# A change to a kernel

A Trainium2 kernel in raw Bass. Each change is traced through the code before it is run; then its result is given, and at the end why.

## The inputs

From the reference program:

~~~python
D_MODEL = 1024
BATCH = 1
SEQ = 256
DEPTH = 2
DEC_BATCH = 8
DEC_SEQ = 4
PAST_LEN = 1024
PAGE_SIZE = 128
N_EVEN = (DEPTH + 1) // 2
N_ODD = DEPTH // 2
HD_A = 64
D_A = D_MODEL // 2
H_A = D_A // HD_A
MOBA_BLOCK = 256
MOBA_TOPK = 3
Q_CHUNK = 16
N_BUCKETS = 32
MAX_DISTANCE = 128
C_CONV = D_MODEL // 2
CONV_W = 31
D_IN_EVEN = 3 * D_A + 2 * C_CONV
D_MIX_EVEN = D_A + C_CONV
D_GM = D_MODEL
GM_CHUNK = 128
G_C = 8
CG = D_GM // G_C
N_MEM = 256
H_X = 4
HD_X = D_MODEL // H_X
N_EXPERTS = 16
N_GROUPS = 4
EPG = N_EXPERTS // N_GROUPS
TOP_K = 2
D_FF = 512
ALPHA = (2 * DEPTH) ** 0.25
BETA = (8 * DEPTH) ** -0.25
LN_EPS = 1e-5
kernel_name = 'hybrid_moba_conv_gmlp_moe_decoder_step'
~~~

The reference program's inputs, by name, type and shape:

~~~text
x_prompt: float32 [1, 256, 1024]
x_sample: float32 [8, 4, 1024]
cache_k: float32 [1, 80, 128, 8, 64]
cache_v: float32 [1, 80, 128, 8, 64]
state_conv: float32 [1, 8, 30, 512]
cache_mem_k: float32 [2, 8, 256, 4, 256]
cache_mem_v: float32 [2, 8, 256, 4, 256]
page_table: int32 [8, 8]
mem_prompt: float32 [1, 256, 1024]
rel_bias: float32 [32, 8]
w_in_even: float32 [1, 1024, 2560]
conv_w: float32 [1, 31, 512]
conv_b: float32 [1, 512]
conv_ln_g: float32 [1, 512]
conv_ln_b: float32 [1, 512]
w_out_even: float32 [1, 1024, 1024]
w_in_odd: float32 [1, 1024, 2048]
sgu_ln_g: float32 [1, 1024]
sgu_ln_b: float32 [1, 1024]
sgu_w: float32 [1, 8, 128, 128]
sgu_b: float32 [1, 8, 128]
w_out_odd: float32 [1, 1024, 1024]
w_xq: float32 [2, 1024, 1024]
w_xkv: float32 [2, 1024, 2048]
w_xo: float32 [2, 1024, 1024]
w_router: float32 [1024, 16]
router_bias: float32 [16]
w_exp_gate: float32 [2, 16, 1024, 512]
w_exp_up: float32 [2, 16, 1024, 512]
w_exp_down: float32 [2, 16, 512, 1024]
ln_g: float32 [2, 3, 1024]
ln_b: float32 [2, 3, 1024]
~~~

## The kernel

This version passes the check below. Parts that the changes do not touch are left out, as marked.

~~~python
from contextlib import ExitStack
import numpy as np
import concourse.bass as bass
from concourse import mybir
ALU = mybir.AluOpType
ACT = mybir.ActivationFunctionType
X = mybir.AxisListType.X
F32 = mybir.dt.float32
I32 = mybir.dt.int32
BF16 = mybir.dt.bfloat16
P = 128
D = 1024
SEQ = 256
DB, DS = 8, 4
NTOK = SEQ + DB * DS
S0 = SEQ
DEPTH = 2
# ... lines 18 to 22 left out
NB_BUCKET, MAXDIST = 32, 128
NMEM, HX, HDX = 256, 4, 256
NE, NG, EPG, DFF = 16, 4, 4, 512
FT = D // P
ALPHA = (2 * DEPTH) ** 0.25
EPS = 1e-5
# ... lines 29 to 35 left out
NACC = 4
C_ID, C_OWN, C_IDX, C_FIRST, C_TRI = 0, 128, 192, 196, 200
C_BEFORE, C_ONCE, C_LIMIT, C_PLACE, C_BLOCK, C_REP, C_SEQ, C_DEAL = 216, 344, 392, 400, 416, 448, 480, 512
NCONST = 524
CAP = 32
NCHUNK = NE + (2 * NTOK - NE) // CAP
NROW = CAP * NCHUNK
# ... lines 43 to 48 left out
def bucket(n):
    n = np.maximum(n, 0)
    half = NB_BUCKET // 2
# ... lines 52 to 58 left out
    row = np.arange(P)
# ... lines 60 to 202 left out
def build(nc, x_prompt, x_sample, cache_k, cache_v, state_conv, cache_mem_k, cache_mem_v, page_table,
# ... lines 204 to 209 left out
    UIDX = {u: i for i, u in enumerate(units)}
    tiles = tile_order()
# ... lines 212 to 219 left out
    with ExitStack() as ctx:
        def sb(name, shape, dt=F32):
            return ctx.enter_context(nc.sbuf_tensor(name, shape, dt))
        def sem(name):
            return ctx.enter_context(nc.semaphore(name))
# ... lines 225 to 231 left out
        arena = sb("arena", [P, 17408])
        cst = sb("cst", [P, NCONST])
# ... lines 234 to 242 left out
        acc = ctx.enter_context(nc.psum_tensor("acc", [P, NACC, 512], F32))
        psS = ctx.enter_context(nc.psum_tensor("psS", [P, 2, 512], F32))
        psN = ctx.enter_context(nc.psum_tensor("psN", [P, 512], F32))
        psV = ctx.enter_context(nc.psum_tensor("psV", [P, 512], F32))
        def view(off, *shape):
            n = int(np.prod(shape))
            v = arena[:, off:off + n]
            if len(shape) == 2:
                return v.rearrange("p (a b) -> p a b", b=shape[1])
            if len(shape) == 3:
                return v.rearrange("p (a b c) -> p a b c", b=shape[1], c=shape[2])
            return v
        def flat(t, a, b):
            return t.rearrange("p f m -> p (f m)")[:, 0:a * b].rearrange("p (a b) -> p a b", b=b)
        ident = cst[:, C_ID:C_ID + P]
# ... lines 258 to 262 left out
        BIAS = view(4096, 8, 384)
# ... lines 264 to 276 left out
        PTP = view(16248, 2, 384)
# ... lines 278 to 293 left out
        PX = view(8192, 8, 256)
        XPT = view(10240, 2, 512)
# ... lines 296 to 299 left out
        YA = view(3072, 3, 1024)
        YB_OF = [view(8192, 3, 1024), view(12800, 3, 1024)]
# ... lines 302 to 308 left out
        ROW = view(11760, 2, 3)
        WT = view(11766, 2, 3)
        IDX = arena[:, 11772:11778].bitcast(I32).rearrange("p (a b) -> p a b", b=3)
        LASTF = view(11778, 1)
        SPARE = arena[0:1, 11779:11780]
# ... lines 314 to 319 stand in the diff
        LOGITS, TOKEN_VAR, SHIFT = psS[:, 0, 0:3 * NE], psS[:, 0, 80:83], psS[:, 0, 64:80]
        ones = view(11904, P)
        OVER = view(12032, NE, NFURTHER)
        PAIR = view(12272, 6, CAP)
        SLOTNO = view(12464, CAP)
        KEY, PLACED = view(12496, NE), view(12512, NE)
        HEAVIER = view(12528, NE - FIXED)
        ORDER, ORDERI = view(12560, NE), arena[:, 12576:12576 + NE].bitcast(I32)
# ... lines 328 to 349 left out
        rows_of = [P, P, DB * DS]
        def dram(name, *shape):
            return nc.dram_tensor(name, shape, F32, kind="Internal").ap()
        by_slot = dram("by_slot", NROW, D)
# ... lines 354 to 396 left out
        mem_in = [sem(f"mem_in{l}") for l in range(DEPTH)]
# ... lines 398 to 415 left out
        gate_up_used = sem("gate_up_used")
        down_used = sem("down_used")
        gathered = [sem(f"gathered{t}") for t in range(3)]
        gathered_first = [sem(f"gathered_first{t}") for t in range(3)]
        var_ready = sem("token_var_ready")
        sd_ready = sem("token_sd_ready")
# ... lines 422 to 427 stand in the diff
            def __init__(self, tag):
                self.match = sem(f"{tag}_match")
                self.picked = sem(f"{tag}_picked")
                self.seq = sem(f"{tag}_next_slots")
# ... lines 432 to 440 left out
                self.down = sem(f"{tag}_down")
                self.y = sem(f"{tag}_y")
                self.stored = sem(f"{tag}_y_stored")
        chunks = [Chunks(f"chunk{l}") for l in range(DEPTH)]
        def matrix_done(sp, j, n):
            sp.wait_ge((gate_up_used, gate_up_used, down_used)[j], n)
# ... lines 447 to 451 left out
        out_rest = sem("out_rest")
# ... lines 453 to 485 left out
        PLACE, turn, at = [], list(range(SLOTS)), 0
        for k in units:
# ... lines 488 to 491 left out
            if k[2] == 0:
                turn = [turn[(at + j) % SLOTS] for j in range(SLOTS)]
                if k[1] + 1 < DEPTH:
# ... lines 495 to 498 left out
            if k[2] == 3 * NE - 1:
                turn = sorted(turn, key=lambda r: max(n for n in range(len(PLACE)) if PLACE[n] == r))
                at = 0
# ... lines 502 to 508 stand in the diff
            total[PLACE[n]] += 16 * (8 if k[0] in "KV" else 4 if k[0][:3] == "mem" else 1)
            LANDED.append(total[PLACE[n]])
        def arrived(eng, u, more=0):
# ... lines 512 to 514 left out
        def sums_to(source):
            return 6 * NORMS.index(source)
# ... lines 517 to 539 left out
        def slot_free(sp, u):
            if BEFORE[u] is None or units[BEFORE[u]][:2] != units[u][:2]:
                if PLACE[u] == WIDE:
                    full(sp, f"xtok{units[u][1]}", 5)
                elif PLACE[u] == MIXQ:
                    sp.wait_ge(router_full, units[u][1] + 1)
                elif PLACE[u] >= SLOTS:
                    full(sp, *(("memT1", 3) if units[u][1] + 1 < DEPTH else ("mktok1", 3)))
                if PLACE[u] in (ARENA_B, ARENA_C):
                    sp.wait_ge(out_mem, 32 * (units[u][1] + 1))
# ... lines 550 to 554 left out
            elif k[0] in ("V", "memV"):
                sp.wait_ge(values_used, 4 * k[1] + k[2] + 1 if k[0] == "V" else 8 + 4 * k[1] + 2 * k[2] + k[3] + 1)
# ... lines 557 to 560 left out
        def _(sp):
            sp.dma_start(xtok[:, 0:2, :], x_prompt[0].rearrange("(t p) d -> p t d", p=P)).then_inc(in_x, 16)
            sp.dma_start(xtok[0:32, 2, :], x_sample.rearrange("b s d -> (b s) d")).then_inc(in_x, 16)
            sp.dma_start(pages[:, :], page_table.rearrange("(a b) n -> a (b n)", a=1)).then_inc(in_pages, 16)
            def mat(w, n):
                return w[:, 512 * n:512 * n + 512].rearrange("(k p) n -> p k n", p=P)
            def load(u, dst8):
                kind = units[u]
                s = unit_in[PLACE[u]]
                if kind[0] in "KV":
                    cache = cache_k if kind[0] == "K" else cache_v
                    _, g, c = kind
                    for b4 in range(4):
                        for t in range(2):
                            at = (4 * g + b4) * NPAGE + 2 * c + t
                            page = sp.value_load(pages[0:1, at:at + 1], min_val=0, max_val=NPHYS - 1)
                            sp.dma_start(dst8[:, 2 * b4 + t, :],
                                         cache[0, bass.ds(page, 1)].rearrange("a t h d -> (a t) (h d)")).then_inc(s, 16)
                    return
                if kind[0] == "memK":
                    _, l, g, h = kind
                    d4 = slot(u).rearrange("p (b t n) -> p b t n", b=4, t=2)
                    for b4 in range(4):
                        rows = cache_mem_k[l, 4 * g + b4].rearrange("(t p) h d -> p t (h d)", p=P)
                        sp.dma_start(d4[:, b4], rows[:, :, 512 * h:512 * h + 512]).then_inc(s, 16)
                    return
                if kind[0] == "memV":
                    _, l, g, t = kind
                    d4 = slot(u).rearrange("p (b n) -> p b n", b=4)
                    for b4 in range(4):
                        rows = cache_mem_v[l, 4 * g + b4].rearrange("(t p) h d -> p t (h d)", p=P)
                        sp.dma_start(d4[:, b4], rows[:, t, :]).then_inc(s, 16)
# ... lines 593 to 601 left out
                sp.dma_start(dst8, src).then_inc(s, 16)
            u = 0
            while u < len(units):
                if units[u] == ("K", 0, 0):
                    sp.wait_ge(in_pages, 16)
                if u == UIDX["V", 0, 0] + SLOTS:
                    sp.wait_ge(kt_read, KSTEPS)
                    sp.dma_start(memtok[0], mem_prompt[0].rearrange("(t p) d -> p t d", p=P)).then_inc(mem_in[0], 16)
# ... lines 610 to 615 left out
                def experts_in(i, first, n):
                    for j in range(3 * n):
# ... lines 618 to 626 left out
                        if j % 3 < 2:
                            sp.dma_start(slot(at), w[l, bass.ds(e, 1)].rearrange("a (p k) n -> p (a k n)", k=8))\
                              .then_inc(unit_in[PLACE[at]], 16)
                        else:
                            sp.dma_start(slot(at).rearrange("p (h n) -> p h n", h=2),
                                         w[l, bass.ds(e, 1)].rearrange("a (h p j) n -> p (a h) (j n)", h=2, j=2))\
                              .then_inc(unit_in[PLACE[at]], 16)
                experts_in(0, True, FIXED)
                sp.wait_ge(steps_ready, l + 1)
# ... lines 636 to 641 stand in the diff
                return pe.matmul(out, lhsT, rhs, start=first, stop=last)
            def project(stage, u, rhs, j0, ready=None, cols=NTOK, order=tuple(range(8))):
                W = slot(u).rearrange("p (k n) -> p k n", k=8)
                arrived(pe, u)
# ... lines 646 to 659 left out
            def mean_of(stage, source, tiles):
                bank_free(pe, stage, 0)
                m = ACC(stage, 0)[:, 0:NTOK]
                pe.wait_ge(tiles_summed, sums_to(source) + 6)
# ... lines 664 to 666 left out
            def var_of(stage, source, squares, count):
                bank_free(pe, stage, 0)
                m = ACC(stage, 0)[:, 0:NTOK]
                if source in DIRECT:
                    pe.wait_ge(squares_summed, square_sums_to(source) + 2)
# ... lines 672 to 676 left out
                else:
                    pe.wait_ge(squares_summed, square_sums_to(source) + 4)
# ... lines 679 to 873 left out
            def memory_values(l, tiles=range(4)):
                for i in tiles:
                    n, t = i // 2, i % 2
                    u = UIDX["xkv", l, 2 + n]
                    W = slot(u).rearrange("p (k n) -> p k n", k=8)
                    arrived(pe, u)
                    bank_free(pe, f"mv{l}", i)
                    for k in range(8):
                        last = mm(ACC(f"mv{l}", i), memT[l][:, k, P * t:P * t + P], W[:, k, :], k == 0, k == 7)
                    last.then_inc(acc_full, 1)
# ... lines 884 to 1037 left out
            def down(S, c, Wd):
# ... lines 1039 to 1061 left out
            def experts(l):
                for i in range(6):
                    t, half = i // 2, i % 2
# ... lines 1065 to 1142 left out
                if l + 1 < DEPTH:
                    memory_keys(l + 1, (2, 3))
                    memory_values(l + 1, (0, 1))
                    for f in range(8):
                        bank_free(pe, f"xf{l}", f)
                        for t, r in enumerate(rows_of):
                            if f == 0:
# ... lines 1150 to 1155 stand in the diff
                        project("u", UIDX["in_odd", n], xT, 4 * n, lambda k: evacuated(pe, f"xf{l - 1}", k))
                    for n in range(2):
                        project("vv", UIDX["in_odd", 2 + n], xT, 4 * n)
                    mean_of("vmean", "vv", vT)
                    for _ in range(WARM_V):
                        mm(psN[:, 0:64], ones_d[:, :], ones_d[:, 0:64], True, True)
# ... lines 1162 to 1174 left out
                    for i in range(6):
                        t, half = i // 2, i % 2
                        n = P if t < 2 else 32
                        bank_free(pe, "vtok", i)
                        for f in range(4):
                            if i < 2:
                                pe.wait_ge(vn_ready, 4 * half + f + 1)
# ... lines 1182 to 1220 left out
        def common(eng, who):
            copy, scale = copier(eng, who), scaler(eng, who)
# ... lines 1223 to 1270 left out
        def sample_rows(eng, who, g):
# ... lines 1272 to 1274 left out
            for f in range(4):
                for r in range(2):
                    rr = slice(64 * r, 64 * r + 64)
                    h = 2 * f + r
                    ins = copy(mixT[rr, f, S0 + 16 * g:S0 + 16 * g + 16].rearrange("p (b q) -> p b q", b=4),
                               a[rr, f, :, 4 * h:4 * h + 4])
            ins.then_inc(emptied[who], 1)
        def ptpo(eng, who, table, l=None):
            copy = copier(eng, who)
            for s, i in table:
# ... lines 1285 to 1289 left out
                if s == "pt":
                    if i >= 2:
                        full(eng, "po", i // 2 - 1)
                    ins = copy(PTP[:, i % 2, :], a[:, 0:384])
                elif s == "po":
                    ins = copy(mixT[:, i, 0:SEQ], a[:, 0:SEQ])
                elif s == "xpt":
                    if i >= 2:
                        full(eng, f"xpo{l}", i - 2)
                    ins = copy(XPT[:, i % 2, :], a)
                else:
                    ins = copy(mixT[:, 2 * i:2 * i + 2, 0:SEQ], a.rearrange("p (f q) -> p f q", f=2))
                ins.then_inc(emptied[who], 1)
        @block.vector
        def _(dve):
            steps = [0]
            def link(ins):
                steps[0] += 1
                ins.then_inc(dve_step, 1)
                dve.wait_ge(dve_step, steps[0])
            taps = [(w, f, part) for w in range(CW) for f in range(3) for part in range(2)]
            def conv_taps(n):
                for _ in range(min(n, len(taps) - done[0])):
# ... lines 1313 to 1316 left out
                    if w:
                        dve.wait_ge(conv_step, done[0] - 5)
                        ins = dve.scalar_tensor_tensor(out=y, in0=u, scalar=tap, in1=y, op0=ALU.mult, op1=ALU.add)
                    else:
                        ins = dve.tensor_scalar(y, u, tap, cparT[:, f, 31:32], ALU.mult, ALU.add)
# ... lines 1322 to 1367 left out
            for i in range(4):
                full(dve, "dbias", i)
                a = ACC("dbias", i).rearrange("p (m h) -> p h m", h=8)
                ins = dve.tensor_copy(BIAS[:, :, 128 + 64 * i:192 + 64 * i], a)
                if i >= 2:
                    ins = dve.tensor_copy(BIAS[:, :, 64 * i - 128:64 * i - 64], a)
# ... lines 1374 to 1434 left out
            def center(stage, zz, n, done, step):
                full(dve, stage, 0)
                m = ACC(stage, 0)[:, 0:NTOK].unsqueeze(1).to_broadcast([P, step, NTOK])
                for c in range(0, n, step):
                    ins = dve.tensor_tensor(zz[:, c:c + step, :], zz[:, c:c + step, :], m, ALU.subtract)
# ... lines 1440 to 1503 left out
            for l in range(DEPTH):
# ... lines 1505 to 1573 left out
                def mem_rows(g):
                    dve.wait_ge(values_used, 8 + 4 * l + 2 * g + 2)
                    dve.tensor_copy(XPV[:, 1, :], psN[:, :]).then_inc(xpv_ready, 1)
                    for half in range(2):
                        full(dve, f"xpvt{l}{g}", half)
                        a = ACC(f"xpvt{l}{g}", half).rearrange("p (f b c) -> p f b c", f=4, b=4)
                        for f in range(4):
                            h = 2 * half + f // 2
                            ins = dve.tensor_copy(mixT[:, 4 * half + f, S0 + 16 * g:S0 + 16 * g + 16].rearrange("p (b q) -> p b q", b=4),
# ... lines 1583 to 1639 left out
                seq = cst[:, C_SEQ:C_SEQ + CAP].unsqueeze(1).to_broadcast([P, 3, CAP])
# ... lines 1641 to 1674 left out
                dve.tensor_scalar(SLOTNO, cst[:, C_SEQ:C_SEQ + CAP], float(CAP), None, ALU.add).then_inc(S.seq, 1)
                link(dve.tensor_tensor(ROW[:, 1, :], ROW[:, 1, :], ROW[:, 0, :], ALU.subtract))
                def pick(c):
                    dve.wait_ge(S.seq, c)
                    dve.tensor_tensor(PAIR, ROW.rearrange("p a t -> p (a t)").unsqueeze(2).to_broadcast([P, 6, CAP]),
                                      SLOTNO.unsqueeze(1).to_broadcast([P, 6, CAP]), ALU.is_equal).then_inc(S.match, 1)
                    dve.wait_ge(S.match, c + 1)
                    dve.wait_ge(S.fetched, c)
                    dve.tensor_tensor(G, PAIR[:, 0:3, :], PAIR[:, 3:6, :], ALU.add).then_inc(S.picked, 1)
                    dve.tensor_scalar(SLOTNO, SLOTNO, float(CAP), None, ALU.add).then_inc(S.seq, 1)
                def hidden(c):
                    dve.wait_ge(S.silu, c + 1)
                    dve.tensor_tensor(H[64:128, :], SG[64:128, :], psS[64:128, 0, 0:256], ALU.mult).then_inc(S.h, 1)
                def hidden_turned(c):
                    dve.wait_ge(S.turned, c + 1)
                    dve.tensor_copy(HT, psN[:, 0:256].rearrange("p (j m) -> p j m", j=2)[:, :, 64:128]).then_inc(S.ht, 1)
                def rows_out(c):
                    dve.wait_ge(S.down, c + 1)
                    for q in range(4):
                        last = dve.tensor_copy(YS[:, 256 * q:256 * q + 256], psV[32 * q:32 * q + 32, 0:256])
                    last.then_inc(S.y, 1)
                pick(1)
                hidden(0)
                pick(2)
                pairs = STEPS.rearrange("p (e j) -> p e j", j=2)
                link(dve.tensor_tensor(SLOT_OF, PLACED.unsqueeze(1).to_broadcast([P, NE, NE]),
                                       cst[:, C_SEQ:C_SEQ + NE].unsqueeze(2).to_broadcast([P, NE, NE]), ALU.is_equal))
                for n, what in enumerate((MORE, BASE, cst[:, C_SEQ:C_SEQ + NE])):
# ... lines 1703 to 1708 stand in the diff
                dve.tensor_copy(IDX, ROW).then_inc(slots_ready, 1)
                dve.wait_ge(steps_ready, l + 1)
                last = dve.value_load(LASTI[0:1, 0:1], min_val=NE - 1, max_val=NCHUNK - 1)
                hidden_turned(0)
                pick(3)
                hidden(1)
                rows_out(0)
                link(dve.tensor_tensor(tmp, sc, top, ALU.mult))
                link(dve.tensor_reduce(mx, tmp.rearrange("p (t e) -> p t e", t=3), X, ALU.add))
                link(dve.reciprocal(mx, mx))
                link(dve.tensor_tensor(COMB, tmp.rearrange("p (t e) -> p t e", t=3),
                                       mx.unsqueeze(2).to_broadcast([P, 3, NE]), ALU.mult))
                for nth in range(2):
                    link(dve.tensor_tensor(PICK, POS, ROW[:, nth, :].unsqueeze(2).to_broadcast([P, 3, NE]), ALU.is_equal))
                    link(dve.scalar_tensor_tensor(out=PICK, in0=PICK, scalar=1.0 / ALPHA, in1=COMB,
# ... lines 1724 to 1751 stand in the diff
                def z_scale(t):
                    r = rows_of[t]
                    dve.wait_ge(sd_ready, 3 * l + t + 1)
# ... lines 1755 to 1783 stand in the diff
            act.dma_start(cst[:, :], const).then_inc(in_const, 16)
            cm["x"]()
            cm["q"]()
            cm["k"]()
            cm["v"]()
            for i in range(4):
                full(act, "g", i)
                act.activation(zT[:, i, :], ACC("g", i)[:, 0:NTOK], ACT.Sigmoid).then_inc(emptied["s"], 1)
            cm["state"]()
            for i in range(2):
                full(act, "sbias", i)
                act.activation(SBIAS[:, 512 * i:512 * i + 512], ACC("sbias", i), ACT.Copy).then_inc(emptied["s"], 1)
# ... lines 1796 to 1800 left out
            def prompt_exp(h):
                for t in range(2):
                    r = slice(0, 128) if t == 0 else slice(128, 384)
                    act.activation(SALL[:, h, r], SALL[:, h, r], ACT.Exp, bias=st[:, 16 + 8 * t + h:17 + 8 * t + h],
                                   accum_out=st[:, 32 + 8 * t + h:33 + 8 * t + h]).then_inc(exp_done, 1)
# ... lines 1806 to 1812 left out
            def sample_softmax(g):
                act.wait_ge(negmax, 2 + g)
                for j in range(5):
                    r = slice(MOBA * j, MOBA * j + MOBA) if j < 4 else slice(PAST, PAST + 32)
                    act.activation(SS[:, r], SS[:, r], ACT.Exp, bias=st[:, 88 + j:89 + j],
                                   accum_out=st[:, 96 + j:97 + j]).then_inc(exp_done, 1)
            def weighted_values(g):
                act.wait_ge(smp_out, g + 1)
                act.activation(PV, psV[:, :], ACT.Copy).then_inc(smp_read, 1)
# ... lines 1822 to 1842 left out
            def memory_values(l, tiles):
                for i in tiles:
                    full(act, f"mv{l}", i)
                    act.activation(mvtok[l][:, i % 2, 512 * (i // 2):512 * (i // 2) + 512], ACC(f"mv{l}", i), ACT.Copy)\
                        .then_inc(emptied["s"], 1)
# ... lines 1848 to 1853 left out
            for f in range(4):
                act.wait_ge(scl_c, f + 1)
                act.activation(mixT[:, 4 + f, :], mixT[:, 4 + f, :], ACT.Silu, bias=cparT[:, f, 33:34],
                               scale=cparT[:, f, 32:33]).then_inc(cv_ready, 1)
# ... lines 1858 to 1877 left out
            def norm_rows(l, t):
                r = rows_of[t]
                act.wait_ge(norm_ready, 3 * l + t + 1)
                act.activation(YA[0:r, t, :], YA[0:r, t, :], ACT.Identity, bias=NM[0:r, t:t + 1],
                               scale=RS[0:r, t:t + 1]).then_inc(normed, 1)
            for l in range(DEPTH):
# ... lines 1884 to 1908 left out
                for h in range(4):
                    act.wait_ge(negmax, nm + h + 1)
                    for t in range(2):
                        ins = act.activation(PX[:, 2 * h + t, :], ACC(f"xs{l}", h)[:, 256 * t:256 * t + 256], ACT.Exp,
                                             bias=st[:, 16 + 2 * h + t:17 + 2 * h + t],
                                             accum_out=st[:, 32 + 2 * h + t:33 + 2 * h + t])
# ... lines 1915 to 1917 left out
                def mem_softmax(g):
                    act.wait_ge(negmax, nm + 4 + g + 1)
                    act.activation(XP[:, g, :], psS[:, g, 0:256], ACT.Exp, bias=st[:, 65 + g:66 + g],
                                   accum_out=st[:, 68 + g:69 + g]).then_inc(exp_done, 1)
                def mem_rows(g):
                    act.wait_ge(values_used, 8 + 4 * l + 2 * g + 2)
                    act.activation(XPV[:, 0, :], psV[:, :], ACT.Copy).then_inc(xpv_ready, 1)
# ... lines 1925 to 1931 left out
                act.wait_ge(out_rest, 16 * (5, 6)[l])
# ... lines 1933 to 1935 left out
                act.activation(SD, VE, ACT.Sqrt).then_inc(router_sd, 1)
# ... lines 1937 to 1949 left out
                def split(c):
                    act.wait_ge(S.fetched, c + 1)
                    act.activation(XR, psS[:, 1, 0:256], ACT.Copy).then_inc(S.split, 1)
# ... lines 1953 to 1957 left out
                def silu(c):
                    act.wait_ge(S.gate_up, c + 1)
                    act.activation(SG[64:128, :], psS[0:64, 0, 0:256], ACT.Silu).then_inc(S.silu, 1)
# ... lines 1961 to 1966 left out
                last = act.value_load(LASTI[0:1, 0:1], min_val=NE - 1, max_val=NCHUNK - 1)
                with act.Fori(0, last) as c:
                    split(c + 2)
                    act.wait_ge(S.h, c + 1)
                    silu(c + 1)
                    take(c + 2)
# ... lines 1973 to 1991 stand in the diff
            pool.dma_start(prow[6:12, :], ln_b.rearrange("l k d -> (l k) d")).then_inc(in_rows, 16)
            pool.dma_start(prow[12:13, :], sgu_ln_g).then_inc(in_rows, 16)
            pool.dma_start(prow[13:14, :], sgu_ln_b).then_inc(in_rows, 16)
            pool.dma_start(crow[0:31, :], conv_w[0]).then_inc(in_rows, 16)
            for i, w in enumerate((conv_b, conv_ln_g, conv_ln_b)):
# ... lines 1997 to 2012 left out
            pool.dma_start(new_v_prompt[0].rearrange(kv, p=P), vtok[:, 0:2, :]).then_inc(out_rest, 16)
            pool.dma_start(new_v_sample[0].rearrange("b s h d -> (b s) (h d)"), vtok[0:32, 2, :]).then_inc(out_rest, 16)
            pool.dma_start(new_conv_sample[0, :, 0:26, :], state_conv[0, :, 4:30, :]).then_inc(out_rest, 16)
# ... lines 2016 to 2020 left out
            pool.dma_start(new_conv_prompt[0, 0], cnew[0:30, 0, :]).then_inc(out_rest, 16)
            pool.dma_start(new_conv_sample[0, :, 26:30, :], cnew[0:32, 1, :]).then_inc(out_rest, 16)
# ... lines 2023 to 2039 left out
            for l in range(DEPTH):
                if l:
                    evacuated(pool, "vtok", 4), evacuated(pool, "vtok", 5)
                    pool.dma_start(new_gmlp_v[0].rearrange("b s d -> (b s) d"), gvtok[0:32, 2, :]).then_inc(out_rest, 16)
                if l == 0:
# ... lines 2045 to 2048 left out
                    for n in range(NXT):
                        r = min(P, NROW - P * n)
                        pool.dma_start(by_slot[P * n:P * n + r], NOUGHT[0:r]).then_inc(slots_zero, 16)
# ... lines 2052 to 2055 left out
                pool.dma_start(new_mem_v[l, 0].rearrange("(t p) h d -> p t (h d)", p=P), mvtok[l]).then_inc(out_mem, 16)
                pool.dma_start(new_mem_k[l, 0].rearrange("(t p) h d -> p t (h d)", p=P), mktok[l]).then_inc(out_mem, 16)
                for i in range(6):
                    evacuated(pool, f"xtok{l}", i)
# ... lines 2060 to 2087 stand in the diff
                    pool.dma_start(BSG, sgu_b.rearrange("a g t -> a (g t)").to_broadcast([P, D])
                                   .rearrange("p (g t) -> p g t", g=8)).then_inc(g_in, 16)
                    pool.dma_start(W4, sgu_w[0, :, 0:4, 0:4].rearrange("g t s -> t g s")).then_inc(g_in, 16)
                    pool.wait_ge(g_in, 48)
# ... lines 2092 to 2103 stand in the diff
        'mem_prompt', 'rel_bias', 'w_in_even', 'conv_w', 'conv_b', 'conv_ln_g', 'conv_ln_b', 'w_out_even',
        'w_in_odd', 'sgu_ln_g', 'sgu_ln_b', 'sgu_w', 'sgu_b', 'w_out_odd', 'w_xq', 'w_xkv', 'w_xo',
        'w_router', 'router_bias', 'w_exp_gate', 'w_exp_up', 'w_exp_down', 'ln_g', 'ln_b']
_OUTS = [(1, SEQ, D), (DB, DS, D), (1, 1, SEQ, HA, HD), (1, 1, SEQ, HA, HD), (1, DB, DS, HA, HD), (1, DB, DS, HA, HD),
         (1, 1, CW - 1, CC), (1, DB, CW - 1, CC), (DEPTH, 1, NMEM, HX, HDX), (DEPTH, 1, NMEM, HX, HDX),
         (1, DB, DS, D)]
# ... lines 2110 to 2126 left out
~~~

## The check

Each version is built for the chip and then run in the instruction-level simulator with its race detector on. The run must end, and the outputs must be finite and agree with the reference within bounds. A version can fail by a data race, a semaphore race, a deadlock, NaN or inf, wrong values, a read of memory that it has not written, or a refusal by the build. The simulator fills memory that was never written with NaN and refuses most reads of bytes that still belong to an earlier tile.

## Change 1, to the kernel above

~~~diff
--- before.py
+++ after.py
@@ -314,6 +314,7 @@
         STEPS = view(11780, 2 * NE)
         STEPI, LASTI = arena[:, 11812:11844].bitcast(I32), arena[:, 11844:11845].bitcast(I32)
         FIRSTI = arena[:, 11845:11846].bitcast(I32)
+        LATEF, LATEI = view(11847, 1), arena[:, 11846:11847].bitcast(I32)
         STATS = view(11848, 3, 2, 6)
         MV = view(11884, 3, 2)
         VE, SD, RS, NM = (view(11890 + 3 * i, 3) for i in range(4))
@@ -422,6 +423,14 @@
         norm_ready = sem("token_norm_ready")
         normed = sem("token_normed")
         ln_rows = sem("final_gain_in")
+        late_ready = sem("late_weights_ready")
+        late_turned = sem("late_weights_turned")
+        late_read = sem("late_weights_read")
+        summed = sem("gathered_rows_summed")
+        kept = sem("last_rows_kept")
+        z_ready = sem("z_ready")
+        act_step = sem("act_step")
+        out_y = sem("out_y")
         all_stored = sem("all_stored")
         y_done = sem("y_done")
         class Chunks:
@@ -502,7 +511,15 @@
         BEFORE = [max([v for v in range(n) if PLACE[v] == PLACE[n]], default=None) for n in range(len(units))]
         def slot(u):
             return place(PLACE[u])
-        GAMMA, BETA = (slot(UIDX["moe", DEPTH - 1, 0])[:, 1024 * n:1024 * n + 1024] for n in range(2))
+        GAMMA, BETA = (slot(UIDX["moe", DEPTH - 1, 3 * NE - 6])[:, 1024 * n:1024 * n + 1024] for n in range(2))
+        free_a, free_b = slot(UIDX["moe", DEPTH - 1, 0]), slot(UIDX["moe", DEPTH - 1, 1])
+        ROWS_A, ROWS_B = (s[:, 0:3072].rearrange("p (t d) -> p t d", t=3) for s in (free_a, free_b))
+        KEPT = free_a[:, 3072:3584].rearrange("p (c k) -> p c k", c=2)
+        LATE = [s[:, 3648:4032].rearrange("p (t q m) -> p t q m", t=3, q=4) for s in (free_a, free_b)]
+        LATE_T = free_b[:, 3072:3648].rearrange("p (c m) -> p c m", c=2)
+        LATE_PSUM = [psN[:, 0:NTOK], acc[:, 3, 0:NTOK]]
+        Z = [acc[:, 0:2, :], acc[:, 2:4, :], psS[:, :, :]]
+        GONE, FLOOR, EPS_Z = view(12528, 2, 6), KEY[:, 0:1], KEY[:, 1:2]
         LANDED = []
         total = [0] * (SLOTS + EXTRA)
         for n, k in enumerate(units):
@@ -636,6 +653,16 @@
                 with sp.Fori(0, (NE - 4) // 3) as i:
                     experts_in(i, False, 3)
                 u += 3 * NE
+                if l + 1 == DEPTH:
+                    sp.wait_ge(gate_up_used, NE * l + NE - 1)
+                    sp.dma_start(GAMMA, ln_g[l, 2:3].to_broadcast([P, D])).then_inc(ln_rows, 16)
+                    sp.dma_start(BETA, ln_b[l, 2:3].to_broadcast([P, D])).then_inc(ln_rows, 16)
+            for t in range(2):
+                sp.wait_ge(y_done, t + 1)
+                sp.dma_start(y_prompt[0, P * t:P * t + P], ROWS_A[:, t, :]).then_inc(out_y, 16)
+            sp.wait_ge(y_done, 3)
+            sp.dma_start(y_sample.rearrange("b s d -> (b s) d"), ROWS_A[0:32, 2, :]).then_inc(out_y, 16)
+            sp.wait_ge(out_y, 48)
         @block.tensor
         def _(pe):
             def mm(out, lhsT, rhs, first, last):
@@ -1150,6 +1177,28 @@
                                 pe.wait_ge(normed, 3 * l + t + 1)
                             last = pe.transpose(ACC(f"xf{l}", f)[:, P * t:P * t + r], YA[0:r, t, P * f:P * f + P], ident[0:r, 0:r])
                         last.then_inc(acc_full, 1)
+                else:
+                    pe.wait_ge(late_ready, 2)
+                    for c in range(2):
+                        for t, r in enumerate(rows_of):
+                            last = pe.transpose(LATE_PSUM[c][:, P * t:P * t + r],
+                                                LATE[c][0:r, t].rearrange("p q m -> p (q m)"), ident[0:r, 0:r])
+                    last.then_inc(late_turned, 1)
+                    for t, r in enumerate(rows_of):
+                        pe.wait_ge(summed, t + 1)
+                        if t == 1:
+                            pe.wait_ge(late_read, 2)
+                        for half in range(2):
+                            mm(Z[t][0:r, half, :], ident[0:r, 0:r], ROWS_A[0:r, t, 512 * half:512 * half + 512], True, False)
+                        for c in range(2):
+                            pe.wait_ge(late_read, c + 1)
+                            if c == 1:
+                                pe.wait_ge(kept, 1)
+                            for q in range(4):
+                                last = mm(Z[t][0:r, q // 2, 256 * (q % 2):256 * (q % 2) + 256],
+                                          LATE_T[32 * q:32 * q + 32, c, P * t:P * t + r], KEPT[32 * q:32 * q + 32, c, :],
+                                          False, c == 1)
+                        last.then_inc(z_ready, 1)
             for l in range(DEPTH):
                 if l:
                     for n in range(2):
@@ -1703,6 +1752,9 @@
                     link(dve.tensor_tensor(SQUARE, SLOT_OF, what.unsqueeze(1).to_broadcast([P, NE, NE]), ALU.mult))
                     link(dve.tensor_reduce(pairs[:, :, n] if n < 2 else ORDER, SQUARE, X, ALU.add))
                 link(dve.tensor_tensor(LASTF, STEPS[:, 2 * NE - 2:2 * NE - 1], STEPS[:, 2 * NE - 1:2 * NE], ALU.add))
+                if l + 1 == DEPTH:
+                    link(dve.tensor_scalar(LATEF, LASTF, 1.0, None, ALU.subtract))
+                    dve.tensor_copy(LATEI, LATEF)
                 dve.tensor_copy(STEPI, STEPS)
                 dve.tensor_copy(ORDERI, ORDER)
                 dve.tensor_copy(LASTI, LASTF).then_inc(steps_ready, 1)
@@ -1724,28 +1776,35 @@
                                                   op0=ALU.mult, op1=ALU.mult))
                     link(dve.tensor_reduce(WT[:, nth, :], PICK, X, ALU.add))
                 hidden_turned(1)
-                with dve.Fori(1, last) as c:
+                with dve.Fori(1, last if l + 1 < DEPTH else last - 1) as c:
                     pick(c + 3)
                     hidden(c + 1)
                     dve.wait_ge(S.stored, 16 * c)
                     rows_out(c)
                     hidden_turned(c + 1)
-                dve.wait_ge(S.stored, 16 * last)
-                rows_out(last)
-                YB = YB_OF[l]
+                if l + 1 < DEPTH:
+                    dve.wait_ge(S.stored, 16 * last)
+                    rows_out(last)
+                YA_L, YB = (YA, YB_OF[l]) if l + 1 < DEPTH else (ROWS_A, ROWS_B)
                 def x_and_first(t):
                     r = rows_of[t]
                     dve.wait_ge(gathered_first[t], 16 * (l + 1))
                     y = YB[0:r, t, :].rearrange("p (m k) -> p m k", k=8)
                     link(dve.scalar_tensor_tensor(out=y, in0=y, scalar=WT[0:r, 1, t:t + 1],
                                                   in1=XSPLIT[0:r, t].rearrange("p k m -> p m k"), op0=ALU.mult, op1=ALU.add))
-                def z_rows(t):
+                def x_and_both(t):
                     r = rows_of[t]
                     dve.wait_ge(gathered[t], 16 * (l + 1))
-                    link(dve.scalar_tensor_tensor(out=YA[0:r, t, :], in0=YA[0:r, t, :], scalar=WT[0:r, 0, t:t + 1],
-                                                  in1=YB[0:r, t, :], op0=ALU.mult, op1=ALU.add))
+                    ins = dve.scalar_tensor_tensor(out=YA_L[0:r, t, :], in0=YA_L[0:r, t, :], scalar=WT[0:r, 0, t:t + 1],
+                                                   in1=YB[0:r, t, :], op0=ALU.mult, op1=ALU.add)
+                    if l + 1 < DEPTH:
+                        link(ins)
+                    else:
+                        ins.then_inc(summed, 1)
+                def z_stats(t, source):
+                    r = rows_of[t]
                     for half in range(2):
-                        ins = dve.bn_stats(STATS[0:r, t, half, :], YA[0:r, t, 512 * half:512 * half + 512])
+                        ins = dve.bn_stats(STATS[0:r, t, half, :], source[:, half, :])
                     link(ins)
                     link(dve.bn_aggr(MV[0:r, t, :], STATS[0:r, t].rearrange("p a b -> p (a b)")))
                     dve.tensor_scalar(VE[0:r, t:t + 1], MV[0:r, t, 1:2], EPS / ALPHA ** 2, None, ALU.add).then_inc(var_ready, 1)
@@ -1755,29 +1814,60 @@
                     link(dve.reciprocal(RS[0:r, t:t + 1], SD[0:r, t:t + 1]))
                     dve.scalar_tensor_tensor(out=NM[0:r, t:t + 1], in0=MV[0:r, t, 0:1], scalar=-1.0, in1=RS[0:r, t:t + 1],
                                              op0=ALU.mult, op1=ALU.mult).then_inc(norm_ready, 1)
-                def y_rows(t):
+                def y_rows(t, middle, away):
                     r = rows_of[t]
+                    dve.wait_ge(sd_ready, 3 * l + t + 1)
+                    link(dve.reciprocal(RS[0:r, t:t + 1], SD[0:r, t:t + 1]))
                     dve.wait_ge(ln_rows, 32)
-                    link(dve.scalar_tensor_tensor(out=YA[0:r, t, :], in0=YA[0:r, t, :], scalar=MV[0:r, t, 0:1],
-                                                  in1=GAMMA[0:r, :], op0=ALU.subtract, op1=ALU.mult))
-                    dve.scalar_tensor_tensor(out=YA[0:r, t, :], in0=YA[0:r, t, :], scalar=RS[0:r, t:t + 1],
+                    link(dve.scalar_tensor_tensor(out=ROWS_A[0:r, t, :], in0=Z[t][0:r].rearrange("p h d -> p (h d)"), scalar=middle,
+                                                  in1=GAMMA[0:r, :], op0=away, op1=ALU.mult))
+                    dve.scalar_tensor_tensor(out=ROWS_A[0:r, t, :], in0=ROWS_A[0:r, t, :], scalar=RS[0:r, t:t + 1],
                                              in1=BETA[0:r, :], op0=ALU.mult, op1=ALU.add).then_inc(y_done, 1)
-                for t in range(3):
-                    x_and_first(t)
-                z_rows(0)
-                z_rows(1)
-                z_scale(0)
-                if l + 1 == DEPTH:
-                    y_rows(0)
-                z_rows(2)
-                z_scale(1)
-                z_scale(2)
+                def late_weights():
+                    seq = cst[:, C_SEQ:C_SEQ + CAP].unsqueeze(1).to_broadcast([P, 6, CAP])
+                    row6, wt6 = ROW.rearrange("p a t -> p (a t)"), WT.rearrange("p a t -> p (a t)")
+                    dve.memset(EPS_Z, EPS / ALPHA ** 2)
+                    link(dve.tensor_scalar(FLOOR, LASTF, float(CAP), float(-CAP), ALU.mult, ALU.add))
+                    dve.tensor_scalar(GONE[:, 0, :], row6, FLOOR, None, ALU.subtract)
+                    link(dve.tensor_scalar(GONE[:, 1, :], row6, FLOOR, float(-CAP), ALU.subtract, ALU.add))
+                    for c in range(2):
+                        link(dve.tensor_tensor(PAIR, GONE[:, c, :].unsqueeze(2).to_broadcast([P, 6, CAP]), seq, ALU.is_equal))
+                        link(dve.tensor_tensor(PAIR, PAIR, wt6.unsqueeze(2).to_broadcast([P, 6, CAP]), ALU.mult))
+                        dve.tensor_tensor(LATE[c], PAIR[:, 0:3, :].unsqueeze(2).to_broadcast([P, 3, 4, CAP]),
+                                          PAIR[:, 3:6, :].unsqueeze(2).to_broadcast([P, 3, 4, CAP]), ALU.add).then_inc(late_ready, 1)
+                        dve.wait_ge(late_ready, c + 1)
+                    link(dve.scalar_tensor_tensor(out=wt6, in0=GONE[:, 0, :], scalar=0.0, in1=wt6, op0=ALU.is_lt, op1=ALU.mult))
+                def rows_kept(c, signal):
+                    dve.wait_ge(S.down, last + c)
+                    dve.tensor_copy(KEPT[:, c, :], psV[:, 0:256]).then_inc(signal, 1)
                 if l + 1 < DEPTH:
+                    for t in range(3):
+                        x_and_first(t)
+                    for t, r in enumerate(rows_of):
+                        x_and_both(t)
+                        z_stats(t, YA[0:r, t].rearrange("p (h d) -> p h d", h=2))
+                        if t:
+                            z_scale(t - 1)
+                    z_scale(2)
                     evac(dve, "v", f"xf{l}", 8, lambda f, a: dve.tensor_scalar(
                         xT[:, f, :], a[:, 0:NTOK], parT[:, f, 3 * l + 2:3 * l + 3], parT[:, f, 3 * l + 8:3 * l + 9], ALU.mult, ALU.add))
                 else:
-                    y_rows(1)
-                    y_rows(2)
+                    late_weights()
+                    hidden(last)
+                    x_and_first(0)
+                    rows_kept(0, S.y)
+                    hidden_turned(last)
+                    x_and_both(0)
+                    x_and_first(1)
+                    x_and_both(1)
+                    rows_kept(1, kept)
+                    x_and_first(2)
+                    x_and_both(2)
+                    dve.wait_ge(z_ready, 1)
+                    z_stats(0, Z[0])
+                    y_rows(0, MV[:, 0, 0:1], ALU.subtract)
+                    y_rows(1, MV[:, 1, 0:1], ALU.add)
+                    y_rows(2, MV[0:32, 2, 0:1], ALU.add)
         @block.scalar
         def _(act):
             cm = common(act, "s")
@@ -1973,19 +2063,36 @@
                 if l + 1 < DEPTH:
                     act.wait_ge(out_mem, 32 * (l + 1))
                     memory_keys(l + 1, (0, 1, 2, 3))
-                for t, r in enumerate(rows_of):
-                    act.wait_ge(var_ready, 3 * l + t + 1)
-                    act.activation(SD[0:r, t:t + 1], VE[0:r, t:t + 1], ACT.Sqrt).then_inc(sd_ready, 1)
-                    if l + 1 < DEPTH and t == 0:
-                        memory_values(l + 1, (0,))
-                    if t and l + 1 < DEPTH:
-                        norm_rows(l, t - 1)
-                if l + 1 < DEPTH:
+                    for t, r in enumerate(rows_of):
+                        act.wait_ge(var_ready, 3 * l + t + 1)
+                        act.activation(SD[0:r, t:t + 1], VE[0:r, t:t + 1], ACT.Sqrt).then_inc(sd_ready, 1)
+                        if t == 0:
+                            memory_values(l + 1, (0,))
+                        else:
+                            norm_rows(l, t - 1)
                     norm_rows(l, 2)
                     memory_values(l + 1, (1,))
                     evac(act, "s", f"xf{l}", 8, lambda f, a: act.activation(
                         xT[:, f, :], a[:, 0:NTOK], ACT.Identity, bias=parT[:, f, 3 * l + 8:3 * l + 9],
                         scale=parT[:, f, 3 * l + 2:3 * l + 3]))
+                else:
+                    act.wait_ge(late_turned, 1)
+                    for c in range(2):
+                        act.activation(LATE_T[:, c, :], LATE_PSUM[c], ACT.Copy).then_inc(late_read, 1)
+                    act.wait_ge(var_ready, 3 * l + 1)
+                    act.activation(SD[:, 0:1], VE[:, 0:1], ACT.Sqrt).then_inc(sd_ready, 1)
+                    for t in (1, 2):
+                        r = rows_of[t]
+                        z, used = Z[t][0:r].rearrange("p h d -> p (h d)"), ROWS_B[0:r, t, :]
+                        total, middle, power = (STATS[0:r, t, 0, 0:1], MV[0:r, t, 0:1], STATS[0:r, t, 0, 1:2])
+                        act.wait_ge(z_ready, t + 1)
+                        act.activation(used, z, ACT.Identity, accum_out=total).then_inc(act_step, 1)
+                        act.wait_ge(act_step, 3 * t - 2)
+                        act.activation(middle, total, ACT.Copy, scale=-1.0 / D).then_inc(act_step, 1)
+                        act.wait_ge(act_step, 3 * t - 1)
+                        act.activation(used, z, ACT.Square, bias=middle, accum_out=power).then_inc(act_step, 1)
+                        act.wait_ge(act_step, 3 * t)
+                        act.activation(SD[0:r, t:t + 1], power, ACT.Sqrt, bias=EPS_Z[0:r], scale=1.0 / D).then_inc(sd_ready, 1)
         @block.gpsimd
         def _(pool):
             pool.dma_start(prow[0:6, :], ln_g.rearrange("l k d -> (l k) d")).then_inc(in_rows, 16)
@@ -2060,28 +2167,36 @@
                 pool.wait_ge(slots_zero, 16 * NXT)
                 S = chunks[l]
                 pool.wait_ge(steps_ready, l + 1)
-                last = pool.value_load(LASTI[0:1, 0:1], min_val=NE - 1, max_val=NCHUNK - 1)
-                with pool.Fori(0, last + 1) as c:
+                if l + 1 < DEPTH:
+                    last = pool.value_load(LASTI[0:1, 0:1], min_val=NE - 1, max_val=NCHUNK - 1)
+                else:
+                    late = pool.value_load(LATEI[0:1, 0:1], min_val=NE - 2, max_val=NCHUNK - 2)
+                with pool.Fori(0, last + 1 if l + 1 < DEPTH else late) as c:
                     pool.wait_ge(S.y, c + 2)
                     pool.dma_start(by_slot[slot_rows(c)], YS).then_inc(S.stored, 16)
-                pool.wait_ge(S.stored, 16 * last)
+                if l + 1 < DEPTH:
+                    pool.wait_ge(S.stored, 16 * last)
+                else:
+                    pool.wait_ge(gate_up_used, NE * l + 1)
+                    pool.wait_ge(S.stored, 16 * late)
                 pool.tensor_tensor(SPARE, LASTF[0:1], LASTF[0:1], ALU.add).then_inc(all_stored, 1)
                 pool.wait_ge(all_stored, 2 * l + 1)
                 pool.wait_ge(out_mem, 32 * (l + 1))
                 pool.wait_ge(slots_ready, l + 1)
+                YA_L, YB_L = (YA, YB_OF[l]) if l + 1 < DEPTH else (ROWS_A, ROWS_B)
                 for t, r in enumerate(rows_of):
-                    pool.indirect_dma_start(YB_OF[l][0:r, t, :], None, by_slot,
+                    pool.indirect_dma_start(YB_L[0:r, t, :], None, by_slot,
                                             bass.IndirectOffsetOnAxis(IDX[0:r, 1, t:t + 1], 0)).then_inc(gathered_first[t], 16)
-                pool.wait_ge(S.stored, 16 * last + 16)
-                pool.tensor_tensor(SPARE, LASTF[0:1], LASTF[0:1], ALU.add).then_inc(all_stored, 1)
-                pool.wait_ge(all_stored, 2 * l + 2)
-                for t, r in enumerate(rows_of):
-                    pool.indirect_dma_start(YA[0:r, t, :], None, by_slot,
-                                            bass.IndirectOffsetOnAxis(IDX[0:r, 0, t:t + 1], 0)).then_inc(gathered[t], 16)
-                if l + 1 == DEPTH:
-                    pool.wait_ge(gate_up_used, NE * l + 1)
-                    pool.dma_start(GAMMA, ln_g[l, 2:3].to_broadcast([P, D])).then_inc(ln_rows, 16)
-                    pool.dma_start(BETA, ln_b[l, 2:3].to_broadcast([P, D])).then_inc(ln_rows, 16)
+                    if l + 1 == DEPTH:
+                        pool.indirect_dma_start(YA_L[0:r, t, :], None, by_slot,
+                                                bass.IndirectOffsetOnAxis(IDX[0:r, 0, t:t + 1], 0)).then_inc(gathered[t], 16)
+                if l + 1 < DEPTH:
+                    pool.wait_ge(S.stored, 16 * last + 16)
+                    pool.tensor_tensor(SPARE, LASTF[0:1], LASTF[0:1], ALU.add).then_inc(all_stored, 1)
+                    pool.wait_ge(all_stored, 2 * l + 2)
+                    for t, r in enumerate(rows_of):
+                        pool.indirect_dma_start(YA[0:r, t, :], None, by_slot,
+                                                bass.IndirectOffsetOnAxis(IDX[0:r, 0, t:t + 1], 0)).then_inc(gathered[t], 16)
                 if l == 0:
                     pool.wait_ge(var_ready, 3)
                     pool.dma_start(WLD, sgu_w[0].rearrange("g t s -> t g s")).then_inc(g_in, 16)
@@ -2092,12 +2207,7 @@
                     pool.affine_select(out=WLD, in_=WLD, pattern=[[0, 8], [-1, 128]], compare_op=ALU.is_ge, fill=0.0,
                                        base=0, channel_multiplier=1).then_inc(w_masked, 1)
                     pool.tensor_copy(W4R, W4.unsqueeze(2).to_broadcast([DS, 8, DB, DS])).then_inc(w_masked, 1)
-            for t in range(2):
-                pool.wait_ge(y_done, t + 1)
-                pool.dma_start(y_prompt[0, P * t:P * t + P], YA[:, t, :]).then_inc(out_rest, 16)
-            pool.wait_ge(y_done, 3)
-            pool.dma_start(y_sample.rearrange("b s d -> (b s) d"), YA[0:32, 2, :]).then_inc(out_rest, 16)
-            pool.wait_ge(out_rest, 16 * 9)
+            pool.wait_ge(out_rest, 16 * 6)
             pool.wait_ge(out_even, 32)
             pool.wait_ge(out_mem, 32 * DEPTH)
 _INS = ['x_prompt', 'x_sample', 'cache_k', 'cache_v', 'state_conv', 'cache_mem_k', 'cache_mem_v', 'page_table',
~~~

### Trace

1. The diff, hunk by hunk.
- Arena words 11846 (LATEI) and 11847 (LATEF) are named.
- Eight semaphores are added.
- GAMMA/BETA move to the slot of moe unit 3*16-6 = 42. The slots of units 0 and 1 become ROWS_A/ROWS_B (0:3072), KEPT (a, 3072:3584), LATE (3648:4032) and LATE_T (b, 3072:3648). Z is acc 0-1, acc 2-3 and psS. LATE_PSUM is psN and acc 3. GONE, FLOOR and EPS_Z reuse HEAVIER and KEY.
- SP loads gamma/beta and stores y.
- PE gets the last-layer tail.
- DVE writes LATEI, shortens its loop and gains late_weights, rows_kept and new row functions.
- ACT splits its statistics.
- Pool stores two chunks fewer, gathers earlier and drops the y stores.

2. Arena words. FIRSTI ends at 11846 and STATS starts at 11848, so 11846 and 11847 fall between printed names. GONE takes 12528..12539, below ORDER at 12560. The slot pieces: 3*1024 = 3072; KEPT 2*256 ends at 3584; LATE 3*4*32 = 384 ends at 4032; LATE_T 2*288 = 576 ends at 3648. None overlap.

3. Are the slots of units 0 and 1 free? Their placement lines are left out. The printed loader runs `sp.Fori(0, (NE - 4) // 3)` with three experts each, so nine fixed places rotate while twelve units are loaded first. The old code wrote GAMMA into unit 0's slot with the wait `NE * l + 1`, the same threshold the new gathers use. With eleven places, units 3..11 name the rotating nine and 0 and 1 stay out. That fits the names but is not proved by printed lines. Unit 42 is expert 14's gate; unit 51 does not exist, so nothing reloads it, and SP waits for `gate_up_used` 31, all of experts 0..14.

4. DVE loop with last = 15. Before it: pick 1, 2, 3; hidden 0, 1; rows_out 0; turned 0, 1. `Fori(1, last - 1)` runs c = 1..13: pick 4..16, hidden 2..14, rows_out 1..13, turned 2..14. The tail does hidden(15), rows_kept(0) waiting S.down >= 15 (chunk 14), turned 15, and rows_kept(1) waiting S.down >= 16 (chunk 15). Every chunk is covered. Pick 17 is gone: does anyone need it? ACT's loop runs c = 0..14, and its last split waits `S.fetched` 17, which is fetch 16, fed by pick 16. The printed consumer needs no pick 17. PE's own loop is left out.

5. S.y. Pool waits `S.y, c + 2` for chunk c, although rows_out(c) is increment c+1. The passing loop reached last+2 with last+1 row copies, so one earlier increment must exist in left-out lines. Pool's last new trip is c = 13 (late = 14), waiting for 15: 1 + 14 row copies (0..13) gives 15. The copy of KEPT 0 makes 16, the same count rows_out(14) made before, so down(15) is released as before.

6. Deadlock through x_and_first(0), which stands before rows_kept(0)? It needs gathered_first, which needs stored 16*14, slots_ready and gate_up_used 17. None depend on rows_kept. ACT's final trip waits S.h 15, given by hidden(14) in the loop. PE waits late_ready 2, summed 1 and kept 1; DVE reaches all of them before its wait on z_ready 1. ACT waits late_turned, var_ready 4, z_ready 2 and 3. The chain has no cycle.

7. Contents of the gathers. Chunks 14 and 15 are not stored in layer 1, so their rows of by_slot hold zeros or layer 0's rows, both written and finite. Do they leak into the result? FLOOR = 15*32-32 = 448. GONE0 = row - 448 and `is_lt` 0 keeps WT only for rows below 448; the others are multiplied by zero. GONE0 in 0..31 selects chunk 14 and GONE1 = row - 480 selects chunk 15, with the old WT read before its masking. ROW holds actual row numbers, since IDX is copied from it after the subtraction. The stores of chunks 0..13 are complete at 16*late, and the dummy Pool op waits as before.

8. Late matmuls. LATE repeats 32 weights over four q, so its transpose gives LATE_T rows 32q+m. KEPT is psV whole, where old rows_out put psV[32q:32q+32] at columns 256q. New output is bank q//2, column 256*(q%2), the same column. The identity matmuls have start=True over each full bank, and the later ones accumulate over the same r partitions. Each clear affects its own bank only, so no partial sum is lost.

9. Row tiles. q=0 and q=1 start at SBUF partitions 0 and 32 and both write one bank with no wait between. The Trainium skill on PSUM warns that different row tiles into one bank and quadrant can collide on silicon. It also says MATMULs start and complete in program order, yet it measured the collision despite that. Whether this simulator models it is not shown. This stays an open risk.

10. PSUM reuse. psN was last read by hidden_turned(15); down(15) needs HT, so PE's transposes follow it. acc 3 is rewritten as Z[1] only after `late_read, 2`. psS as Z[2] follows summed 3 (after DVE's hidden(15)) and late_read 2 (after ACT's splits). Acc's earlier evacuations before the expert loop are in left-out lines. DVE reads acc 0-1 while PE writes 2-3; ACT reads 2-3 while PE writes psS. y_rows(1) and y_rows(2) follow sd_ready 5 and 6, after ACT's reads of those same banks.

11. Is every late operand written first? LATE_T: late_read 1 and 2. KEPT 0: program order before x_and_both(0), whose summed 1 PE awaits. KEPT 1: `kept`. EPS_Z's memset precedes linked operations, then late_ready, late_turned and ACT. LATEI is copied before the LASTI copy that raises steps_ready on DVE's in-order queue. FLOOR, GONE, PAIR and wt6 are each linked before their dependent read; the unlinked GONE0 precedes a linked instruction.

12. ACT chain. For t=1 the waits are 1, 2, 3 and for t=2 they are 4, 5, 6, equal to the increments made. middle = -sum/1024, used as the Square bias and then with ADD in y_rows; t=0 uses the positive mean and SUBTRACT. SD = sqrt(power/1024 + EPS/ALPHA^2), matching the old formula. ACT overwrites ROWS_B[t] after z_ready t+1, which follows DVE's read through summed. The local name `total` shadows the outer list only inside the ACT function.

13. Operand legality. The LATE add has three free dims on each side, within the three-dim form. y_rows has one PSUM tensor input and one SBUF tensor. PSUM is written only as fp32. Row starts 0/32/64/96 are allowed tile positions.

14. Tail. Pool drops three out_rest stores and its count goes from 9 to 6. SP waits out_y 48 for its three. ln_rows reaches 32 from SP's two loads.

15. Weighing. Counts, masks and waits close. The riskiest new access is the late accumulation into Z reading KEPT and LATE_T, closed by `pe.wait_ge(kept, 1)` and `late_read`. What remains is the unprinted placement of unit 1 and the row-tile writes into one bank. Forecast: the version should pass.

Verdict before the run: it passes the check (chance of passing: 77 in 100).

### Result

The version failed with a data race.

~~~text
PsumBankConflict: PSUM bank conflict (core 0): PE WRITE(acc) and the earlier PE WRITE(acc) both use PSUM bank 0, partitions 0-31, and nothing orders them: the earlier instruction is PE instruction #6074 and engine PE is only synchronized with PE instructions through #6071. PSUM collision: two Tensor Engine matmuls from different row tiles (stationary operands at SBUF partitions 0 and 32, tiling mode 32x128) write the same PSUM bank quadrant (partitions 0-127 and 0-127) without ordering. The PE array runs different row tiles of one tiling mode concurrently; on trn2 this is NRT error 1004 (PSUM_COLLISION) at 4 or more fp32 columns per matmul and silently wrong sums at 1-2 columns.
Prior Instruction I-7638 :  PE Matmult wait:S[late_weights_read]>=1 out=[dt.float32@acc_set:[[2048, 128], [1, 256]]] in=[dt.float32@ring_set+19456:[[24576, 32], [1, 256]], dt.float32@ring_set+23552:[[24576, 32], [1, 128]]] start_tensor_calc=False stop_tensor_calc=False tile_size=(32, 128) tile_position=(0, 0) 
Current Instruction I-7639 :  PE Matmult out=[dt.float32@acc_set+256:[[2048, 128], [1, 256]]] in=[dt.float32@ring_set+805888:[[24576, 32], [1, 256]], dt.float32@ring_set+809984:[[24576, 32], [1, 128]]] start_tensor_calc=False stop_tensor_calc=False tile_size=(32, 128) tile_position=(32, 0) 
~~~

## Trying a fix

Step 9 named this fault: #6074 is `q=0` in row tile 0, and the current matmul is `q=1` in row tile 32, both in acc bank 0. Each needs its predecessor's completion, across `q` and `c`; PE can count it on `late_turned`.

~~~diff
--- before.py
+++ after.py
@@ -1196,7 +1196,10 @@
                                 pe.wait_ge(kept, 1)
                             for q in range(4):
+                                pe.wait_ge(late_turned, 7 * t + 4 * c + q + 1)
                                 last = mm(Z[t][0:r, q // 2, 256 * (q % 2):256 * (q % 2) + 256],
                                           LATE_T[32 * q:32 * q + 32, c, P * t:P * t + r], KEPT[32 * q:32 * q + 32, c, :],
                                           False, c == 1)
+                                if 4 * c + q < 7:
+                                    last.then_inc(late_turned, 1)
                         last.then_inc(z_ready, 1)
             for l in range(DEPTH):
~~~

Within each `t`, seven matmuls raise `late_turned` and the eighth keeps `z_ready`; the waits run 1..8, 8..15, 15..22, matching the transposes' 1 plus 21. ACT's wait for 1 precedes the new increments through `late_read`. For `t == 2` the waits also order the 32-row identity matmuls. No semaphore or space is added; the larger risk is a second fault later in the tail. Chance of passing: 84 in 100.

The patched version stopped with an error in the simulator.

~~~text
RuntimeError: I-7651: start=False matmul into acc outside an open accumulation group in that PSUM bank (none started, already stopped, or the data belongs to another group): missing start=True?
~~~

### A second try, on top of the first

The first fault is gone: no bank conflict is reported, and an accumulation fault that it hid now shows. The identity matmul opens one group over a whole acc bank with `start=True`. Two column halves then add to it: `q` 0 and 1 in the first bank, 2 and 3 in the second. The line `False, c == 1)` passes `stop=True` for every `q` of `c == 1`, so `q == 0` closes the bank's group and `q == 1` arrives after the close. Counting one number per wait and matmul from the first message's I-7638, I-7651 is likely `t == 0`, `c == 1`, `q == 1`. The same slip stands at `q` 2 and 3 and for every `t`. Only the bank's last matmul, at odd `q`, may stop it.

~~~diff
--- before.py
+++ after.py
@@ -1199,5 +1199,5 @@
                                 last = mm(Z[t][0:r, q // 2, 256 * (q % 2):256 * (q % 2) + 256],
                                           LATE_T[32 * q:32 * q + 32, c, P * t:P * t + r], KEPT[32 * q:32 * q + 32, c, :],
-                                          False, c == 1)
+                                          False, c == 1 and q % 2 == 1)
                                 if 4 * c + q < 7:
                                     last.then_inc(late_turned, 1)
~~~

Each bank's group now opens at the identity matmul, takes four late matmuls and closes at `q` 1 or 3 of `c == 1`. The waits put that matmul last in its bank, and readers still wait on `z_ready`. The remaining risk is that the simulator tracks the stop by the columns written, leaving the even half open, or that a fault in the tail's statistics was hidden. The message speaks of the bank, which favours passing. Chance of passing: 85 in 100.

The patched version passed the check.

The run confirms both patches together; the first alone did not pass, the second was not run alone, and the patched version was not run on a chip. The fault is cured with more order than needed. "Each needs its predecessor's completion" is false: `q == 2` follows `q == 1` of another bank. Waits at odd `q` alone, given in-order completion, would order every pair; the others give up overlap across banks. For `t == 2`, "a whole acc bank" is a psS bank.

## Why change 1 failed

The deciding rule is on the Trainium skill's PSUM page: software must order TensorE writes from different row tiles of one tiling mode into one bank and quadrant, and disjoint columns do not help. A chip would be harmed too, since each of these matmuls writes far more columns than the measured error needs. Before the change DVE summed the last layer's gathered rows, so these matmuls did not exist.

The second rule is the simulator's: among matmuls that write the same quadrants of one bank and are issued as `mm` issues them here, with only `start` and `stop` given, one with `stop=True` closes the group at all columns, so only the last matmul of a group there may carry it. The same page reports that `last_mm` has no observable effect on hardware, so this second fault is one of the check's bookkeeping, and the second patch only quiets the check.

The trace in hindsight. Step 9 reached the pair and cited the collision. It then left it as "an open risk" because "Whether this simulator models it is not shown". The page reports the collision as measured on trn2, so the finding was firm enough to forecast a failure. The result shows that the check models it and counts it as a data race.

Step 13 closed the row starts as "allowed tile positions". That is legality of each operand alone and says nothing about two tiles in one bank. Step 8 worked out that column 256*(q%2) lies in bank q//2, and concluded that no partial sum is lost. It looked at what `start=True` clears and did not ask when the flag `c == 1` stops each bank's group, which is the fault that the second run showed. The printed loop `for q in range(4)`, with `32 * q` as row start, `q // 2` as bank and `c == 1` as stop flag, shows both patterns, but the check's rule for the stop is shown only by the second message.

Step 15 then called the late accumulation into Z "closed by `pe.wait_ge(kept, 1)` and `late_read`". Those waits order the operands, and nothing in them orders the row tiles against each other. It listed the first fault among what remains and still forecast a pass.

To carry over. When a change splits a contraction into matmuls whose operands start at different 32-partition rows, list row tile, output bank and start and stop flags for each. Writes from two row tiles of one tiling mode into one bank and quadrant with nothing ordering them are a fault, even at disjoint columns, and in this check, for matmuls issued as `mm` issues them here, only the last matmul of a group into its bank and quadrant, whatever the columns, may stop it.
